# State-space and differential-attention mixer followed by a top-4 mixture of experts

A Trainium2 kernel in raw Bass, and a series of changes to it. Each change is traced through the code, then its result is given.

The kernel first mixes 256 tokens with a state-space branch and a differential-attention branch, then routes each token to 4 of 32 experts. Routed tokens are handled in blocks of 64 slots, and the tensor, scalar and vector engines each run their own loop over the same `blocks` passes, the sync engine over all but the first; the vector engine reads expert and first slot from `table_row`. In a pass the tensor engine adds bias and up-projection into `B[0]` and `B[1]`, scatters the previous block's `y_s` into `B[4]` to `B[7]`, transposes `selw` in `B[3]`, gathers the next block into `B[2]` and `B[3]`, and runs the down-projection into `B[3]`. The vector engine builds the one-hot matrices `selw` and `selg` and the gated product `act_s`, the scalar engine computes the sigmoid and empties banks into `xg`, `swT0`, `swT1`, `actT` and `y_s`, and the sync engine loads weights. In these loops only counting semaphores such as `xg_ps`, `glu_sb`, `act` and `ysb` order the engines, each compared with a value computed from the pass number `b`.

## The inputs

The reference program's inputs, by name, type and shape:

~~~text
x: float32 [1, 256, 1024]
norm1_g: float32 [1, 1024]
w_in: float32 [1, 1024, 4096]
b_gate: float32 [1, 2048]
ssm_a_re: float32 [1, 32, 64]
ssm_a_im: float32 [1, 32, 64]
ssm_log_dt: float32 [1, 32]
ssm_b_re: float32 [1, 32, 64, 16]
ssm_b_im: float32 [1, 32, 64, 16]
ssm_c_re: float32 [1, 32, 16, 64]
ssm_c_im: float32 [1, 32, 16, 64]
ssm_d: float32 [1, 512]
ssm_w_glu: float32 [1, 512, 512]
ssm_b_glu: float32 [1, 512]
q_norm_g: float32 [1, 64]
k_norm_g: float32 [1, 64]
lambda_q1: float32 [1, 64]
lambda_k1: float32 [1, 64]
lambda_q2: float32 [1, 64]
lambda_k2: float32 [1, 64]
subln_g: float32 [1, 128]
w_proj_ssm: float32 [1, 512, 1024]
w_proj_att: float32 [1, 512, 1024]
w_out: float32 [1, 1024, 1024]
norm2_g: float32 [1, 1024]
w_router: float32 [1, 1024, 32]
b_router: float32 [1, 32]
w_up: float32 [1, 32, 1024, 2048]
b_up: float32 [1, 32, 2048]
w_down: float32 [1, 32, 1024, 1024]
b_down: float32 [1, 32, 1024]
~~~

## The kernel

This version passes the check below. Parts that the changes do not touch are left out, as marked.

~~~python
import math
from contextlib import ExitStack
import concourse.bass as bass
from concourse import mybir
ALU = mybir.AluOpType
ACT = mybir.ActivationFunctionType
F32 = mybir.dt.float32
I32 = mybir.dt.int32
U32 = mybir.dt.uint32
AX = mybir.AxisListType.X
P = 128
D = 1024
TOK = 256
TT = TOK // P
KT = D // P
G, PS, H = 32, 64, 16
GG = G // 2
S = G * H
L = P // H
NC = TOK // L
HEADS, SUB = 4, 64
AW = HEADS * 2 * SUB
WIN = S + 3 * AW + 2 * D
CHUNK = 64
E, TOPK = 32, 4
SLOTS = 64
EXTRA = TOK * TOPK // (SLOTS + 1)
TABLE = E + EXTRA + 1
ALPHA, LIMIT, EPS = 1.702, 7.0, 1e-6
LAMBDA_INIT = 0.8 - 0.6 * math.exp(0.0)
BIG = 1e30
ROUND = 1.5 * 2.0 ** 23
# ... lines 33 to 35 left out
PIECE = 256
RING = 3
SEMS = """ident x_in a_in c_in b_in vec_in d_in lam_in dve_step pool_step x_sq x_var x_rs xn xT_ps xT dt
# ... lines 39 to 41 left out
 prob lam_e lam_n wt w_ps w_sb oT_ps o_sq o_ms o_var o_rs oT ps_ssm ps_att mixed h h_sq
 h_var h_rs hn hT_ps hT lg_ps lg_sb lgt_ps top_e top_x gw rk_ps gT_ps gT bd_in bias_ps table_out
 table_in table bup_z sel xg_ps xg swt_ps swT glu_sb sig act aT2_ps aT2 ysb scat up_used dn_used
 bup_used dsel fin fin_out wr_in g2_in loop_z u_turn wg bb_rep gated""".split()
def mixer_and_experts(nc, a, out):
    ctx = ExitStack()
    with ctx:
        KB = 256
        arena = ctx.enter_context(nc.sbuf_tensor("arena", [P, 207 * KB], F32))
        u_dram = nc.dram_tensor("u_scratch", (TOK, S), F32, kind="Internal").ap()
        table_dram = nc.dram_tensor("table_scratch", (P, 3), I32, kind="Internal").ap()
        def at(kb, *dims):
            n = 1
            for d in dims:
                n *= d
            o = int(kb * KB)
            v = arena[:, o:o + n]
            names = "abcd"[:len(dims)]
            if len(dims) > 1:
                v = v.rearrange(f"p ({' '.join(names)}) -> p {' '.join(names)}",
                                **{k: d for k, d in zip(names, dims)})
            return v
        up_w = at(0, KT, 2 * D)
        dn_w = at(64, KT, D)
        CW = 9 * H
        CR = at(0, GG, 2, CW)
        CI = at(18, GG, 2, CW)
        WR = at(36, GG, P)
        WI = at(44, GG, P)
        KK = at(36, G, P)
        WIN_M = at(52, GG, 2, P)
        MM = at(68, G, P)
        tA = at(68, GG, 9, H)
        tB = at(172, GG, 9, H)
        U = at(84, 8, 4, NC)
# ... lines 77 to 124 left out
        def sm(o, *dims):
            n = 1
            for d in dims:
                n *= d
            v = small[:, o:o + n]
            names = "abc"[:len(dims)]
            if len(dims) > 1:
                v = v.rearrange(f"p ({' '.join(names)}) -> p {' '.join(names)}",
                                **{k: d for k, d in zip(names, dims)})
            return v
# ... lines 135 to 163 left out
        act_s = at(134, 4 * P)
        glu_t = at(136, 4 * P)
        lin_t = at(138, 4 * P)
        sig_t = at(140, 4 * P)
        actT = at(142, 4, 2, SLOTS)
        y_s = at(144, 4 * P)
        selw = at(146, TT, P)
        swT0, swT1 = at(147, TT, P), at(148, TT, P)
# ... lines 172 to 192 left out
        B = [ctx.enter_context(nc.psum_tensor(f"bank{i}", [P, 512], F32)) for i in range(8)]
        s = {n: ctx.enter_context(nc.semaphore(n)) for n in SEMS}
        slot_in = [ctx.enter_context(nc.semaphore(f"slot{i}_in")) for i in range(RING)]
        up_in = [ctx.enter_context(nc.semaphore(f"up{i}_in")) for i in range(KT)]
        dn_in = [ctx.enter_context(nc.semaphore(f"dn{i}_in")) for i in range(KT // 2)]
        piece_used = ctx.enter_context(nc.semaphore("piece_used"))
        bup_in = ctx.enter_context(nc.semaphore("bup_in"))
# ... lines 200 to 220 left out
        def pv(i):
            return stream[i % RING].rearrange("p a b -> p (a b)").rearrange("p (q n) -> p q n", q=4)
        w_up, w_dn, b_up = a["w_up"][0], a["w_down"][0], a["b_up"][0]
        pairs = [(gg, g2) for gg in range(GG) for g2 in range(2)]
        def probs(u, sub):
            return prob[:, u % 2, :].rearrange("p (s k) -> p s k", s=2)[:, sub, 0:P * (u % 2 + 1)]
        block = ctx.enter_context(nc.Block())
        @block.sync
        def _(sp):
            sp.dma_start(hx, a["x"][0].rearrange("(t p) n -> p t n", p=P)).then_inc(s["x_in"], 16)
            for src, o in ((a["ssm_a_re"], 0), (a["ssm_a_im"], 1)):
                sp.dma_start(natA[0:GG, o, :], src[0].rearrange("(g t) p -> g (t p)", t=2))\
                  .then_inc(s["a_in"], 16)
            sp.dma_start(dts[0:GG], a["ssm_log_dt"][0].rearrange("(g t) -> g t", t=2))\
              .then_inc(s["a_in"], 16)
            for i in range(25):
                if i >= RING:
                    sp.wait_ge(piece_used, i - RING + 1)
                for dst, src in piece(i):
                    sp.dma_start(dst, src).then_inc(slot_in[i % RING], 16)
                if i == 16:
                    sp.wait_ge(s["y_ps"], 1)
                    sp.wait_ge(s["yT_ps"], 2)
                if i >= 16:
                    k = i - 16
                    if k < KT:
                        sp.dma_start(up_w[:, k, :], w_up[0, P * k:P * k + P, :]).then_inc(up_in[k], 16)
                    if k >= 5:
                        j = k - 5
                        sp.dma_start(dn_w[:, 2 * j:2 * j + 2, :],
                                     w_dn[0, 2 * P * j:2 * P * (j + 1), :].rearrange("(k p) n -> p k n", p=P))\
                          .then_inc(dn_in[j], 16)
            sp.wait_ge(s["bup_z"], 1)
            sp.dma_start(bup[0:1, :], b_up[0:1, :]).then_inc(bup_in, 16)
            sp.wait_ge(s["table_in"], 16)
            blocks = sp.value_load(table_row[0:1, 2:3], min_val=E, max_val=E + EXTRA)
            with sp.Fori(1, blocks) as b:
                e = sp.value_load(table_row[0:1, bass.ds(3 * b, 1)], min_val=0, max_val=E - 1)
                sp.wait_ge(s["bup_used"], b)
                sp.dma_start(bup[0:1, :], b_up[bass.ds(e, 1), :]).then_inc(bup_in, 16)
                for k in range(KT):
                    sp.wait_ge(s["up_used"], KT * b - KT + k + 1)
                    sp.dma_start(up_w[:, k, :],
                                 w_up[bass.ds(e, 1), P * k:P * k + P, :].rearrange("o p n -> p (o n)"))\
                      .then_inc(up_in[k], 16)
                for j in range(KT // 2):
                    sp.wait_ge(s["dn_used"], 4 * b - 4 + j + 1)
                    sp.dma_start(dn_w[:, 2 * j:2 * j + 2, :],
                                 w_dn[bass.ds(e, 1), 2 * P * j:2 * P * (j + 1), :]
                                 .rearrange("o (k p) n -> p (o k) n", p=P)).then_inc(dn_in[j], 16)
            for t in range(TT):
                for n in range(2):
                    sp.wait_ge(s["fin"], 2 * t + n + 1)
                    sp.dma_start(out[0, P * t:P * t + P, 512 * n:512 * n + 512],
                                 hx[:, t, 512 * n:512 * n + 512]).then_inc(s["fin_out"], 16)
            sp.wait_ge(s["fin_out"], 64)
        @block.gpsimd
        def _(pool):
# ... lines 279 to 286 left out
            def link(ins):
                steps[0] += 1
                ins.then_inc(s["pool_step"], 1)
                pool.wait_ge(s["pool_step"], steps[0])
# ... lines 291 to 322 left out
                             (g1, a["norm1_g"][0].rearrange("(k p) -> p k", p=P)),
                             (subg, a["subln_g"][0].rearrange("(p o) -> p o", o=1)),
                             (br_col[0:E], a["b_router"][0].rearrange("(p o) -> p o", o=1))):
                pool.dma_start(dst, src, allow_slow_non_contiguous=True).then_inc(s["vec_in"], 16)
            for t in range(4):
                pool.dma_start(bglu[32 * t:32 * t + 32],
                               a["ssm_b_glu"][0][P * t:P * t + P].rearrange("(q r) -> r q", q=4),
                               allow_slow_non_contiguous=True)\
                    .then_inc(s["vec_in"], 16)
            for t in range(2):
                pool.dma_start(qg[64 * t:64 * t + 64], a["q_norm_g"][0].rearrange("(p o) -> p o", o=1))\
                    .then_inc(s["vec_in"], 16)
                pool.dma_start(kg[64 * t:64 * t + 64], a["k_norm_g"][0].rearrange("(p o) -> p o", o=1))\
                    .then_inc(s["vec_in"], 16)
            for i, n in enumerate(("lambda_q1", "lambda_k1", "lambda_q2", "lambda_k2")):
                pool.dma_start(lamrow[:, i, :], a[n][0:1, :].to_broadcast([P, SUB])).then_inc(s["lam_in"], 16)
            pool.dma_start(dB.rearrange("p g h -> p (g h)"), a["ssm_d"][0:1, :].to_broadcast([P, S]))\
                .then_inc(s["d_in"], 16)
            pool.wait_ge(s["u_sb"], 2)
            pool.dma_start(u_dram.rearrange("(t p) n -> p t n", p=P), u_tm).then_inc(s["u_out"], 16)
            pool.wait_ge(s["u_out"], 16)
            for j in range(4):
                pool.dma_start(uc[32 * j:32 * j + 32],
                               u_dram[:, P * j:P * j + P].rearrange("(c s) n -> c s n", s=L))\
                    .then_inc(s["u_back"], 16)
            pool.wait_ge(s["win_t"], 1)
            pool.wait_ge(s["xT_ps"], 4)
            for dst, src in ((bbR, bbr), (bbI, bbi)):
                pool.tensor_copy(dst, src.unsqueeze(2).to_broadcast([P, GG, L, H])).then_inc(s["bb_rep"], 1)
            pool.memset(MM, 0.0).then_inc(s["m_zero"], 1)
            pool.wait_ge(s["m_zero"], 1)
            pool.wait_ge(s["kk_d"], 1)
            for t in range(L):
                pool.dma_start(MM[H * t:H * t + H, :, H * t:P], KK[H * t:H * t + H, :, 0:P - H * t])\
                    .then_inc(s["m_in"], 16)
            pool.wait_ge(s["s_prev"], 1)
            for t, lo in ((0, 64), (1, 0)):
                pool.tensor_copy(qz[lo:lo + 64, t], tq[lo:lo + 64].unsqueeze(1).to_broadcast([64, HEADS, TOK]))
                pool.tensor_copy(kz[lo:lo + 64, t], tk[lo:lo + 64].unsqueeze(1).to_broadcast([64, HEADS, TOK]))\
                    .then_inc(s["kz_fill"], 1)
                pool.wait_ge(s["kz_fill"], t + 1)
            pool.wait_ge(s["mixed"], 4)
            pool.dma_start(wr, a["w_router"][0].rearrange("(k p) n -> p k n", p=P)).then_inc(s["wr_in"], 16)
            pool.dma_start(g2b, a["norm2_g"][0:1, :].to_broadcast([P, D])).then_inc(s["g2_in"], 16)
            pool.wait_ge(piece_used, 25)
            pool.memset(bup, 0.0).then_inc(s["bup_z"], 1)
            pool.memset(bdn, 0.0)
            pool.memset(gwT, 0.0)
            pool.memset(y_s, 0.0)
            pool.memset(swT0, 0.0)
            link(pool.memset(swT1, 0.0))
            pool.dma_start(bdn[0:E, :], a["b_down"][0]).then_inc(s["bd_in"], 16)
            pool.memset(iota[:, 4 * SLOTS:], 4.0 * TOK).then_inc(s["loop_z"], 1)
            pool.wait_ge(s["table"], 1)
            pool.dma_start(table_dram, table_i[:, 0:3]).then_inc(s["table_out"], 16)
            pool.wait_ge(s["table_out"], 16)
            pool.dma_start(table_row[0:1, :], table_dram.rearrange("(o q) c -> o (q c)", o=1))\
                .then_inc(s["table_in"], 16)
        @block.tensor
        def _(pe):
            def piece_arrived(i):
                pe.wait_ge(slot_in[i % RING], 16 * sum(len(piece(j)) for j in range(i % RING, i + 1, RING)))
            def transposes(jobs):
                for dst, src in jobs:
                    last = pe.transpose(dst, src, ident[0:src.shape[0], 0:src.shape[0]])
                return last
            pe.wait_ge(s["ident"], 1)
            pe.wait_ge(s["aT_in"], 1)
            transposes([(B[4][:, GG * i:GG * i + GG], natA[0:GG, i, :]) for i in range(4)])\
                .then_inc(s["aT_ps"], 1)
            pe.wait_ge(s["c_in"], 64)
            for ri in range(2):
                transposes([(B[5 + ri][:, P * i:P * i + P], c_sb[:, ri, i].rearrange("p d n -> p (d n)"))
                            for i in range(4)]).then_inc(s["cT_ps"], 1)
            pe.wait_ge(s["xn"], 2)
            for t in range(TT):
                for half in range(2):
                    transposes([(B[2 * t + half][:, P * k:P * k + P],
                                 xn[:, t, P * (4 * half + k):P * (4 * half + k) + P]) for k in range(4)])\
                        .then_inc(s["xT_ps"], 1)
            pe.wait_ge(s["xT"], 4)
            def z_columns(first, banks):
                for i in (first, first + 1):
                    piece_arrived(i)
                    w, c = stream[i % RING], PIECE * (i - first)
                    for t in range(TT):
                        for k in range(KT):
                            last = pe.matmul(B[banks[t]][:, c:c + PIECE], xnT[:, k, P * t:P * t + P],
                                             w[:, k, :], start=(k == 0), stop=(k == KT - 1))
                    last.then_inc(piece_used, 1)
            z_columns(0, (0, 1))
            z_columns(2, (2, 3))
            pe.wait_ge(s["cp_ready"], 1)
            z_columns(4, (4, 5))
            z_columns(6, (6, 7))
            pe.wait_ge(s["win_t"], 1)
            pe.wait_ge(s["qk_tm"], 4)
# ... lines 420 to 509 left out
            def scores(u):
                h, t = units[u]
                if u >= 2:
                    pe.wait_ge(s["prob"], 2 * (u - 1))
                for sub in range(2):
                    last = pe.matmul(B[u % 2][:, TOK * sub:TOK * sub + P * (t + 1)],
                                     qz[:, sub, h, P * t:P * t + P], kz[:, sub, h, 0:P * (t + 1)],
                                     start=True, stop=True)
                last.then_inc(s["score"], 1)
            def turn_w(u):
                h, t = units[u]
                pe.wait_ge(s["wt"], u + 1)
                if u >= 2:
                    pe.wait_ge(s["w_sb"], u - 1)
                transposes([(B[2 + u % 2][:, P * j:P * j + P], wmix[:, u % 2, P * j:P * j + P])
                            for j in range(t + 1)]).then_inc(s["w_ps"], 1)
            def values(u):
                h, t = units[u]
                pe.wait_ge(s["w_sb"], u + 1)
                if u == 0:
                    pe.wait_ge(s["yT"], 2)
                for j in range(t + 1):
                    last = pe.matmul(B[4 + h // 2][:, TOK * (h % 2) + P * t:TOK * (h % 2) + P * t + P],
                                     v_tm[:, j, P * h:P * h + P], wTs[:, u % 2, j, :],
                                     start=(j == 0), stop=(j == t))
                last.then_inc(s["oT_ps"], 1)
# ... lines 536 to 602 left out
            pe.wait_ge(s["hT"], 4)
            pe.wait_ge(s["wr_in"], 16)
            for k in range(KT):
                last = pe.matmul(B[0][0:E, 0:TOK], wr[:, k, :], hT[:, k, :], start=(k == 0), stop=(k == KT - 1))
            last.then_inc(s["lg_ps"], 1)
            pe.wait_ge(s["lg_sb"], 1)
            transposes([(B[1][:, E * t:E * t + E], lgT[0:E, P * t:P * t + P]) for t in range(TT)])\
                .then_inc(s["lgt_ps"], 1)
            pe.wait_ge(s["gw"], 1)
            o = B[0][:, 256:256 + 3 * E]
            pe.matmul(o[:, 0:E], ltri, routed[:, 0, :], start=True, stop=True)
            pe.matmul(o[:, E:2 * E], ones, routed[:, 0, :], start=True, stop=False)
            pe.matmul(o[:, E:2 * E], ltri, routed[:, 1, :], start=False, stop=True)
            pe.matmul(o[:, 2 * E:], ones, routed[:, 0, :], start=True, stop=False)
            pe.matmul(o[:, 2 * E:], ones, routed[:, 1, :], start=False, stop=True).then_inc(s["rk_ps"], 1)
            transposes([(B[1][0:E, 128 + P * t:128 + P * t + P], gw[:, t, :]) for t in range(TT)])\
                .then_inc(s["gT_ps"], 1)
            pe.wait_ge(s["gT"], 1)
            pe.wait_ge(s["bd_in"], 16)
            for t in range(TT):
                for n in range(2):
                    last = pe.matmul(B[4 + 2 * t + n][:, :], gwT[:, P * t:P * t + P],
                                     bdn[:, 512 * n:512 * n + 512], start=True, stop=False,
                                     skip_group_check=True)
            last.then_inc(s["bias_ps"], 1)
            def gather(block_plus_1):
                pe.wait_ge(s["sel"], block_plus_1)
                for k in range(KT):
                    if k == 4:
                        pe.wait_ge(s["swT"], block_plus_1 - 1)
                    for t in range(TT):
                        last = pe.matmul(B[2 + k // 4][:, P * (k % 4):P * (k % 4) + P],
                                         hn[:, t, P * k:P * k + P], selg[:, t, :],
                                         start=(t == 0), stop=(t == TT - 1))
                    if k % 4 == 3:
                        last.then_inc(s["xg_ps"], 1)
            def scatter():
                for t in range(TT):
                    for n, sw in enumerate((swT0, swT1)):
                        last = pe.matmul(B[4 + 2 * t + n][:, :], sw[:, t, :], y_s, start=False, stop=False,
                                         skip_group_check=True)
                last.then_inc(s["scat"], 1)
            pe.wait_ge(s["table_in"], 16)
            blocks = pe.value_load(table_row[0:1, 2:3], min_val=E, max_val=E + EXTRA)
            pe.wait_ge(s["loop_z"], 1)
            gather(1)
            with pe.Fori(0, blocks) as b:
                pe.wait_ge(bup_in, 16 * b + 16)
                pe.wait_ge(s["glu_sb"], b)
                pe.wait_ge(s["xg"], 2 * b + 2)
                for n in range(2):
                    for h in range(2):
                        last = pe.matmul(B[n][64 * h:64 * h + 64, :], e0,
                                         bup[:, D * h + 512 * n:D * h + 512 * n + 512],
                                         start=True, stop=False, skip_group_check=True)
                last.then_inc(s["bup_used"], 1)
                for k in range(KT):
                    pe.wait_ge(up_in[k], 16 * b + 16)
                    for n in range(2):
                        for h in range(2):
                            last = pe.matmul(B[n][64 * h:64 * h + 64, :], xg[:, k, :],
                                             up_w[:, k, D * h + 512 * n:D * h + 512 * n + 512],
                                             start=False, stop=(k == KT - 1), skip_group_check=True)
                    last.then_inc(s["up_used"], 1)
                pe.wait_ge(s["ysb"], b)
                scatter()
                pe.wait_ge(s["dsel"], b + 1)
                transposes([(B[3][:, P * t:P * t + P], selw[:, t, :]) for t in range(TT)])\
                    .then_inc(s["swt_ps"], 1)
                gather_b = b + 2
                pe.wait_ge(s["sel"], gather_b)
                for k in range(KT):
                    if k == 4:
                        pe.wait_ge(s["swT"], b + 1)
                    for t in range(TT):
                        last = pe.matmul(B[2 + k // 4][:, P * (k % 4):P * (k % 4) + P],
                                         hn[:, t, P * k:P * k + P], selg[:, t, :],
                                         start=(t == 0), stop=(t == TT - 1))
                    if k % 4 == 3:
                        last.then_inc(s["xg_ps"], 1)
                pe.wait_ge(s["act"], b + 1)
                pe.wait_ge(s["xg"], 2 * b + 3)
                transposes([(B[2][:, P * j:P * j + P], act_s[:, P * j:P * j + P]) for j in range(4)])\
                    .then_inc(s["aT2_ps"], 1)
                pe.wait_ge(s["aT2"], b + 1)
                pe.wait_ge(s["xg"], 2 * b + 4)
                for k in range(KT):
                    if k % 2 == 0:
                        pe.wait_ge(dn_in[k // 2], 16 * b + 16)
                    for n in range(2):
                        last = pe.matmul(B[3][64 * n:64 * n + 64, :], actT[:, k % 4, k // 4, :],
                                         dn_w[:, k, 512 * n:512 * n + 512],
                                         start=(k == 0), stop=(k == KT - 1), skip_group_check=True)
                    if k % 2 == 1:
                        last.then_inc(s["dn_used"], 1)
            pe.wait_ge(s["ysb"], blocks)
            scatter()
        @block.scalar
        def _(act):
            act.wait_ge(s["a_in"], 48)
            act.activation(dts[0:GG], dts[0:GG], ACT.Exp).then_inc(s["dt"], 1)
            act.wait_ge(s["x_in"], 16)
            for t in range(TT):
                act.activation(xn[:, t, :], hx[:, t, :], ACT.Square, accum_out=xs[:, t:t + 1])\
                    .then_inc(s["x_sq"], 1)
            act.wait_ge(s["x_var"], 1)
            act.activation(xr, xs, ACT.Sqrt).then_inc(s["x_rs"], 1)
            act.wait_ge(s["trig"], 1)
            act.activation(mg[:, 0, :], pa[:, 2, :], ACT.Exp)
            act.activation(mg[:, 1, :], pa[:, 2, :], ACT.Exp, scale=float(L))
            act.activation(tr[:, 3, :], tr[:, 2, :], ACT.Sin)
            act.activation(tr[:, 4, :], tr[:, 1, :], ACT.Sin).then_inc(s["sincos"], 1)
            for t in range(TT):
                act.wait_ge(piece_used, 2)
                act.activation(u_tm[:, t, :], B[t][:, :], ACT.Copy).then_inc(s["u_sb"], 1)
            act.wait_ge(s["lam_e"], 1)
            act.activation(lamv[:, 0:2], lamv[:, 2:4], ACT.Exp).then_inc(s["lam_n"], 1)
            for n, dst in enumerate((q_tm, k_tm)):
                act.wait_ge(piece_used, 4 + 2 * n)
                for t in range(TT):
                    act.activation(dst[:, t, :], B[2 + 2 * n + t][:, :], ACT.Square)\
                        .then_inc(s["q_sq"], 1)
            act.wait_ge(piece_used, 8)
            for t in range(TT):
                act.activation(v_tm[:, t, :], B[6 + t][:, :], ACT.Copy).then_inc(s["v_sb"], 1)
            act.wait_ge(s["qk_var"], 1)
            act.activation(qv, qv, ACT.Sqrt).then_inc(s["qk_rs"], 1)
            for f in range(8):
                act.wait_ge(s["wT_ps"], f + 1)
                act.activation(WIN_M[:, 2 * f:2 * f + 2].rearrange("p a b c -> p (a b c)"),
                               B[4 + f % 4][:, :], ACT.Copy).then_inc(s["wT_sb"], 1)
            act.wait_ge(s["u_back"], 64)
            act.activation(uc2.rearrange("p r s h -> p s r h"), uc.rearrange("p s (r h) -> p s r h", h=H),
                           ACT.Copy).then_inc(s["u_turn"], 1)
            for f in range(8):
                act.wait_ge(s["kk_ps"], f + 1)
                act.activation(KK[:, 4 * f:4 * f + 4].rearrange("p a b -> p (a b)"),
                               B[4 + f % 4][:, :], ACT.Copy).then_inc(s["kk_sb"], 1)
            for m in range(2):
                act.wait_ge(s["U_ps"], m + 1)
                act.activation(U[:, 4 * m:4 * m + 4].rearrange("p a b c -> p (a b c)"),
                               B[4 + m][:, :], ACT.Copy).then_inc(s["U_sb"], 1)
            for m in range(2):
                act.wait_ge(s["st_ps"], m + 1)
# ... lines 747 to 749 left out
            def gate(n):
                f = n // 2
                act.wait_ge(piece_used, 9 + f)
                act.activation(gates[:, n, :], B[f % 4][:, TOK * (n % 2):TOK * (n % 2) + TOK],
                               ACT.Sigmoid, bias=bgate[:, n:n + 1]).then_inc(s["gate_sb"], 1)
# ... lines 755 to 780 left out
            def softmax(u):
                t = u % 2
                act.wait_ge(s["smax"], u + 1)
                if u >= 2:
                    act.wait_ge(s["wt"], u - 1)
                for sub in range(2):
                    act.activation(probs(u, sub), B[u % 2][:, TOK * sub:TOK * sub + P * (t + 1)], ACT.Exp,
                                   bias=nmx[:, u % 2, sub:sub + 1], scale=SUB ** -0.5,
                                   accum_out=rsum[:, u % 2, sub:sub + 1]).then_inc(s["prob"], 1)
            def turned(u):
                t = u % 2
                act.wait_ge(s["w_ps"], u + 1)
                if u >= 2:
                    act.wait_ge(s["oT_ps"], u - 1)
                act.activation(wTs[:, u % 2, 0:t + 1, :].rearrange("p a b -> p (a b)"),
                               B[2 + u % 2][:, 0:P * (t + 1)], ACT.Copy).then_inc(s["w_sb"], 1)
            def glu_sigmoid():
                for q in range(4):
                    if q == 0:
                        act.wait_ge(s["glu_ps"], 1)
                    if q == 2:
                        act.wait_ge(piece_used, 17)
                    act.activation(ge1[:, 2 * q:2 * q + 2].rearrange("p a b c -> p (a b c)"),
                                   B[6 + q // 2][:, TOK * (q % 2):TOK * (q % 2) + TOK],
                                   ACT.Sigmoid, bias=bglu[:, q:q + 1]).then_inc(s["glu_s"], 1)
            softmax(0)
            softmax(1)
            for u in range(8):
                turned(u)
                if u + 2 < 8:
                    softmax(u + 2)
            glu_sigmoid()
            for m in range(2):
                act.wait_ge(s["oT_ps"], 4 * m + 4)
                act.activation(o2[:, 2 * m:2 * m + 2, :].rearrange("p a b -> p (a b)"), B[4 + m][:, :],
                               ACT.Square).then_inc(s["o_sq"], 1)
            act.wait_ge(s["o_var"], 1)
            act.activation(o_rs, o_rs, ACT.Sqrt).then_inc(s["o_rs"], 1)
            for t in range(TT):
                act.wait_ge(s["h"], 2 * t + 2)
                act.activation(hn[:, t, :], hx[:, t, :], ACT.Square, accum_out=xs[:, t:t + 1])\
                    .then_inc(s["h_sq"], 1)
            act.wait_ge(s["h_var"], 1)
            act.activation(xr, xs, ACT.Sqrt).then_inc(s["h_rs"], 1)
            for t in range(TT):
                for half in range(2):
                    act.wait_ge(s["hT_ps"], 2 * t + half + 1)
                    act.activation(hT[:, 4 * half:4 * half + 4, P * t:P * t + P],
                                   B[4 + 2 * t + half][:, :].rearrange("p (k n) -> p k n", k=4),
                                   ACT.Copy).then_inc(s["hT"], 1)
            act.wait_ge(s["top_e"], 1)
            for t in range(TT):
                act.activation(top_w[:, t, 0:TOPK], top_v[:, t, 0:TOPK], ACT.Exp,
                               bias=xs[:, t:t + 1], accum_out=xr[:, t:t + 1]).then_inc(s["top_x"], 1)
            def gathered(n):
                act.activation(xg[:, 4 * n:4 * n + 4, :],
                               B[2 + n][:, :].rearrange("p (k c) -> p k c", k=4)[:, :, 0:SLOTS],
                               ACT.Copy).then_inc(s["xg"], 1)
            act.wait_ge(s["table_in"], 16)
            blocks = act.value_load(table_row[0:1, 2:3], min_val=E, max_val=E + EXTRA)
            for n in range(2):
                act.wait_ge(s["xg_ps"], n + 1)
                gathered(n)
            with act.Fori(0, blocks) as b:
                act.wait_ge(s["glu_sb"], b + 1)
                act.activation(sig_t, glu_t, ACT.Sigmoid, scale=ALPHA).then_inc(s["sig"], 1)
                act.wait_ge(s["swt_ps"], b + 1)
                act.activation(swT0[0:64].rearrange("p a b -> p (a b)"), B[3][0:64, 0:2 * P], ACT.Copy)
                act.activation(swT1[64:P].rearrange("p a b -> p (a b)"), B[3][64:P, 0:2 * P], ACT.Copy)\
                    .then_inc(s["swT"], 1)
                for n in range(2):
                    act.wait_ge(s["xg_ps"], 2 * b + 3 + n)
                    gathered(n)
                act.wait_ge(s["aT2_ps"], b + 1)
                act.activation(actT.rearrange("p a b c -> p (a b c)"), B[2][:, :], ACT.Copy)\
                    .then_inc(s["aT2"], 1)
                act.wait_ge(s["dn_used"], 4 * b + 4)
                act.activation(y_s, B[3][:, :], ACT.Copy).then_inc(s["ysb"], 1)
        @block.vector
        def _(dve):
            steps = [0]
            def link(ins):
                steps[0] += 1
                ins.then_inc(s["dve_step"], 1)
                dve.wait_ge(s["dve_step"], steps[0])
            TTo, TS, STT = dve.tensor_tensor, dve.tensor_scalar, dve.scalar_tensor_tensor
            dve.wait_ge(s["dt"], 1)
            dtb = dts[0:GG].unsqueeze(2).to_broadcast([GG, 2, PS])
            for i in range(2):
                last = TTo(natA[0:GG, 2 + i, :].rearrange("p (t n) -> p t n", t=2),
                           natA[0:GG, i, :].rearrange("p (t n) -> p t n", t=2), dtb, ALU.mult)
            last.then_inc(s["aT_in"], 1)
            dve.wait_ge(s["x_sq"], 2)
            link(TS(xs, xs, 1.0 / D, EPS, ALU.mult, ALU.add))
            dve.reciprocal(xs, xs).then_inc(s["x_var"], 1)
            dve.wait_ge(s["x_rs"], 1)
            for t in range(TT):
                TS(xn[:, t, :], hx[:, t, :], xr[:, t:t + 1], None, ALU.mult).then_inc(s["xn"], 1)
            dve.wait_ge(s["vec_in"], 16 * 12)
            for t in range(TT):
                for half in range(2):
                    dve.wait_ge(s["xT_ps"], 2 * t + half + 1)
                    TTo(xnT[:, 4 * half:4 * half + 4, P * t:P * t + P],
                        B[2 * t + half][:, :].rearrange("p (k n) -> p k n", k=4),
                        g1[:, 4 * half:4 * half + 4].unsqueeze(2).to_broadcast([P, 4, P]), ALU.mult)\
                        .then_inc(s["xT"], 1)
            dve.wait_ge(s["aT_ps"], 1)
            link(dve.tensor_copy(pa.rearrange("p a b -> p (a b)"), B[4][:, 0:4 * GG]))
            kk, r, rc = tr[:, 0, :], tr[:, 1, :], tr[:, 2, :]
            sn, cs = tr[:, 4, :], tr[:, 3, :]
            link(TS(kk, pa[:, 3, :], 1 / (2 * math.pi), ROUND, ALU.mult, ALU.add))
            link(TS(kk, kk, ROUND, None, ALU.subtract))
            link(STT(r, kk, -TWO_PI_1, pa[:, 3, :], ALU.mult, ALU.add))
# ... lines 894 to 919 left out
            def per_pair(v, n):
                return v.unsqueeze(2).to_broadcast([P, GG, n])
# ... lines 922 to 951 left out
            def four(v, n, e):
                return v.unsqueeze(2).to_broadcast([P, GG, n, H]) if e else \
                    v.unsqueeze(3).to_broadcast([P, GG, n, H])
# ... lines 955 to 1067 left out
            def row_max(u):
                t = u % 2
                dve.wait_ge(s["score"], u + 1)
                if u >= 2:
                    dve.wait_ge(s["prob"], 2 * (u - 1))
                link(dve.tensor_reduce(smx[:, u % 2, :], B[u % 2][:, :].rearrange("p (s k) -> p s k", s=2)
                                       [:, :, 0:P * (t + 1)], AX, ALU.max))
                TS(nmx[:, u % 2, :], smx[:, u % 2, :], -SUB ** -0.5, None, ALU.mult).then_inc(s["smax"], 1)
            def difference(u):
                t = u % 2
                dve.wait_ge(s["prob"], 2 * u + 2)
                link(dve.reciprocal(rinv[:, u % 2, :], rsum[:, u % 2, :]))
                link(TTo(rinv[:, u % 2, 1:2], rinv[:, u % 2, 1:2], lamv[:, 4:5], ALU.mult))
                if u >= 2:
                    dve.wait_ge(s["w_ps"], u - 1)
                wu = wmix[:, u % 2, 0:P * (t + 1)]
                link(TS(wu, probs(u, 1), rinv[:, u % 2, 1:2], None, ALU.mult))
                STT(wu, probs(u, 0), rinv[:, u % 2, 0:1], wu, ALU.mult, ALU.add).then_inc(s["wt"], 1)
# ... lines 1086 to 1149 left out
            dve.wait_ge(s["top_x"], 2)
            link(dve.reciprocal(xr, xr))
            for t in range(TT):
                last = TS(top_w[:, t, 0:TOPK], top_w[:, t, 0:TOPK], xr[:, t:t + 1], None, ALU.mult)
            link(last)
            pick = lgT.rearrange("p (t e k) -> p t e k", t=TT, k=TOPK)
            for t in range(TT):
                for k in range(TOPK):
                    last = TS(pick[:, t, :, k], iota[:, 0:E], top_f[:, t, k:k + 1], top_w[:, t, k:k + 1],
                              ALU.is_equal, ALU.mult)
            link(last)
            link(dve.tensor_reduce(gw, pick, AX, ALU.add))
            TS(routed, gw, 0.0, None, ALU.is_gt).then_inc(s["gw"], 1)
            dve.wait_ge(s["rk_ps"], 1)
            o = B[0][:, 256:256 + 3 * E]
            link(STT(rank.rearrange("p t e -> p (t e)"), o[:, 0:TT * E], 1.0,
                     routed.rearrange("p t e -> p (t e)"), ALU.add, ALU.mult))
            TS(rank, rank, 1.0, None, ALU.subtract)
            link(dve.tensor_copy(cnt, o[:, 2 * E:]))
            dve.wait_ge(s["loop_z"], 1)
            dve.wait_ge(s["gT_ps"], 1)
            dve.tensor_copy(gwT[0:E], B[1][0:E, 128:128 + TOK]).then_inc(s["gT"], 1)
            link(TS(ovf, cnt, float(SLOTS), None, ALU.is_gt))
            link(STT(ovf, cnt, 2.0 * SLOTS, ovf, ALU.is_gt, ALU.add))
            link(STT(ovf, cnt, 3.0 * SLOTS, ovf, ALU.is_gt, ALU.add))
            link(dve.tensor_tensor_scan(cum, ones[:, 0:E], ovf, 0.0, ALU.mult, ALU.add))
            link(TS(before, cum, iop, None, ALU.is_le))
            dve.tensor_reduce(tabf[:, 0:1], before, AX, ALU.add)
            link(TTo(ovt, before, ovf, ALU.mult))
            link(dve.tensor_reduce(tabf[:, 1:2], ovt, AX, ALU.add))
            link(TS(tabf[:, 3:4], iop, 0.0, None, ALU.is_lt))
            link(TS(tabf[:, 4:5], iop, float(E), tabf[:, 3:4], ALU.add, ALU.mult))
            link(TTo(tabf[:, 0:1], tabf[:, 0:1], tabf[:, 4:5], ALU.add))
            link(TS(tabf[:, 0:1], tabf[:, 0:1], float(E - 1), None, ALU.min))
            link(TTo(tabf[:, 1:2], iop, tabf[:, 1:2], ALU.subtract))
            link(TS(tabf[:, 1:2], tabf[:, 1:2], 1.0, float(SLOTS), ALU.add, ALU.mult))
            link(TS(tabf[:, 3:4], tabf[:, 3:4], -1.0, 1.0, ALU.mult, ALU.add))
            link(TTo(tabf[:, 1:2], tabf[:, 1:2], tabf[:, 3:4], ALU.mult))
            link(TS(tabf[:, 1:2], tabf[:, 1:2], 0.0, 3.0 * SLOTS, ALU.max, ALU.min))
            link(TS(tabf[:, 2:3], cum[:, E - 1:E], float(E), None, ALU.add))
            dve.tensor_copy(table_i[:, 0:3], tabf[:, 0:3]).then_inc(s["table"], 1)
            def one_hot(dst, e, first, weighted):
                for t in range(TT):
                    last = TS(dst[:, t, :].rearrange("p (d n) -> p d n", d=2),
                              iota[:, bass.ds(first, SLOTS)].unsqueeze(1).to_broadcast([P, 2, SLOTS]),
                              rank[:, t, bass.ds(e, 1)], gw[:, t, bass.ds(e, 1)] if weighted else None,
                              ALU.is_equal, *((ALU.mult,) if weighted else ()))
                return last
            one_hot(selg, 0, 0, False).then_inc(s["sel"], 1)
            dve.wait_ge(s["table_in"], 16)
            blocks = dve.value_load(table_row[0:1, 2:3], min_val=E, max_val=E + EXTRA)
            with dve.Fori(0, blocks) as b:
                e = dve.value_load(table_row[0:1, bass.ds(3 * b, 1)], min_val=0, max_val=E - 1)
                first = dve.value_load(table_row[0:1, bass.ds(3 * b + 1, 1)], min_val=0, max_val=3 * SLOTS)
                e_next = dve.value_load(table_row[0:1, bass.ds(3 * b + 3, 1)], min_val=0, max_val=E - 1)
                first_next = dve.value_load(table_row[0:1, bass.ds(3 * b + 4, 1)], min_val=0,
                                            max_val=3 * SLOTS)
                dve.wait_ge(s["swt_ps"], b)
                one_hot(selw, e, first, True).then_inc(s["dsel"], 1)
                dve.wait_ge(s["xg_ps"], 2 * b + 2)
                one_hot(selg, e_next, first_next, False).then_inc(s["sel"], 1)
                dve.wait_ge(s["up_used"], KT * b + KT)
                for n in range(2):
                    v = B[n][:, :].rearrange("p (j two) -> p two j", two=2)
                    TS(glu_t[:, 256 * n:256 * n + 256], v[:, 0, :], LIMIT, None, ALU.min)
                    last = TS(lin_t[:, 256 * n:256 * n + 256], v[:, 1, :], LIMIT, -LIMIT, ALU.min, ALU.max)
                last.then_inc(s["glu_sb"], 1)
                dve.wait_ge(s["glu_sb"], b + 1)
                STT(lin_t, lin_t, 1.0, glu_t, ALU.add, ALU.mult).then_inc(s["gated"], 1)
                dve.wait_ge(s["gated"], b + 1)
                dve.wait_ge(s["sig"], b + 1)
                TTo(act_s, lin_t, sig_t, ALU.mult).then_inc(s["act"], 1)
            dve.wait_ge(s["scat"], blocks + 1)
            for t in range(TT):
                for n in range(2):
                    TTo(hx[:, t, 512 * n:512 * n + 512], hx[:, t, 512 * n:512 * n + 512],
                        B[4 + 2 * t + n][:, :], ALU.add).then_inc(s["fin"], 1)
_INS = ["x", "norm1_g", "w_in", "b_gate", "ssm_a_re", "ssm_a_im", "ssm_log_dt", "ssm_b_re", "ssm_b_im",
        "ssm_c_re", "ssm_c_im", "ssm_d", "ssm_w_glu", "ssm_b_glu", "q_norm_g", "k_norm_g", "lambda_q1",
        "lambda_k1", "lambda_q2", "lambda_k2", "subln_g", "w_proj_ssm", "w_proj_att", "w_out", "norm2_g",
        "w_router", "b_router", "w_up", "b_up", "w_down", "b_down"]
def kernel(**inputs):
    import numpy as np
    import concourse.bacc as bacc
    from concourse.bass_utils import run_bass_kernel_spmd
    nc = bacc.Bacc("TRN2", target_bir_lowering=False, num_devices=1)
    arrays, aps = {}, {}
    for name in _INS:
        v = np.ascontiguousarray(inputs[name])
        arrays[f"in_{name}"] = v
        aps[name] = nc.dram_tensor(f"in_{name}", v.shape, mybir.dt.from_np(v.dtype), kind="ExternalInput").ap()
    out = nc.dram_tensor("out_y", (1, TOK, D), F32, kind="ExternalOutput").ap()
    mixer_and_experts(nc, aps, out)
    r = run_bass_kernel_spmd(nc, [arrays], core_ids=[0])
    return r.results[0]["out_y"]
~~~

## The check

Each version is built for the chip and then run in the instruction-level simulator with its race detector on. The run must end, and the outputs must be finite and agree with the reference within bounds. A version can fail by a data race (a PSUM bank conflict among them), a semaphore race, a deadlock, NaN or inf, wrong values, a read of memory that it has not written, or a refusal by the build. The simulator fills memory that was never written with NaN and refuses most reads of bytes that still belong to an earlier tile.

## Change 1, to the kernel above

~~~diff
--- before.py
+++ after.py
@@ -1204,9 +1204,8 @@
                 e_next = dve.value_load(table_row[0:1, bass.ds(3 * b + 3, 1)], min_val=0, max_val=E - 1)
                 first_next = dve.value_load(table_row[0:1, bass.ds(3 * b + 4, 1)], min_val=0,
                                             max_val=3 * SLOTS)
-                dve.wait_ge(s["swt_ps"], b)
+                dve.wait_ge(s["xg_ps"], 2 * b + 2)
                 one_hot(selw, e, first, True).then_inc(s["dsel"], 1)
-                dve.wait_ge(s["xg_ps"], 2 * b + 2)
                 one_hot(selg, e_next, first_next, False).then_inc(s["sel"], 1)
                 dve.wait_ge(s["up_used"], KT * b + KT)
                 for n in range(2):
~~~

The change makes the vector engine wait for `xg_ps` at `2 * b + 2`, instead of `swt_ps` at `b`, before it writes `selw`; `selg` is written after the same wait. Two things are to be checked: whether that count of `xg_ps` guarantees that the previous pass's transposes have finished reading `selw`, and whether the tensor engine can reach that count without needing `dsel` at `b + 1`.

`gather(1)` adds 2 to `xg_ps`, at `k == 3` and `k == 7`, and each pass's gather adds 2 more. The count reaches `2 * b + 2` only with the last gather matmul of pass b - 1, or of `gather(1)` when b is 0. The transposes reading `selw` in that pass stand ahead of that gather. The Trainium skill's TensorE page makes a transpose a matmul and has matmuls complete in program order, so `selw` has been read. In pass 0 no transpose of `selw` has run. The same gather reads `selg`, so that write is covered too.

In pass b - 1 the transposes wait for `dsel` at b, and the gather for `sel` at b + 1 and `swT` at b. The vector engine's pass b - 1 supplies `dsel` and `sel`. `swT` needs `swt_ps` at b, from those transposes, and `glu_sb` at b, given once `up_used` is `8 * b`, counted by matmuls ahead of the gather. `dsel` at b + 1 is first needed behind this gather, in pass b, so no circle forms.

Verdict: it passes the check.

Result: the version passed the check.

## Change 2, on top of change 1

This one passes the check and is taken as given; some later changes start from it.

~~~diff
--- before.py
+++ after.py
@@ -368,7 +368,7 @@
             pool.memset(bup, 0.0).then_inc(s["bup_z"], 1)
             pool.memset(bdn, 0.0)
             pool.memset(gwT, 0.0)
-            pool.memset(y_s, 0.0)
+            pool.memset(y_s, 0.0).then_inc(s["ysb"], 1)
             pool.memset(swT0, 0.0)
             link(pool.memset(swT1, 0.0))
             pool.dma_start(bdn[0:E, :], a["b_down"][0]).then_inc(s["bd_in"], 16)
@@ -648,7 +648,7 @@
             gather(1)
             with pe.Fori(0, blocks) as b:
                 pe.wait_ge(bup_in, 16 * b + 16)
-                pe.wait_ge(s["glu_sb"], b)
+                pe.wait_ge(s["glu_sb"], b + 1)
                 pe.wait_ge(s["xg"], 2 * b + 2)
                 for n in range(2):
                     for h in range(2):
@@ -664,7 +664,7 @@
                                              up_w[:, k, D * h + 512 * n:D * h + 512 * n + 512],
                                              start=False, stop=(k == KT - 1), skip_group_check=True)
                     last.then_inc(s["up_used"], 1)
-                pe.wait_ge(s["ysb"], b)
+                pe.wait_ge(s["ysb"], b + 1)
                 scatter()
                 pe.wait_ge(s["dsel"], b + 1)
                 transposes([(B[3][:, P * t:P * t + P], selw[:, t, :]) for t in range(TT)])\
@@ -695,7 +695,7 @@
                                          start=(k == 0), stop=(k == KT - 1), skip_group_check=True)
                     if k % 2 == 1:
                         last.then_inc(s["dn_used"], 1)
-            pe.wait_ge(s["ysb"], blocks)
+            pe.wait_ge(s["ysb"], blocks + 1)
             scatter()
         @block.scalar
         def _(act):
@@ -842,7 +842,7 @@
                 act.wait_ge(s["xg_ps"], n + 1)
                 gathered(n)
             with act.Fori(0, blocks) as b:
-                act.wait_ge(s["glu_sb"], b + 1)
+                act.wait_ge(s["glu_sb"], b + 2)
                 act.activation(sig_t, glu_t, ACT.Sigmoid, scale=ALPHA).then_inc(s["sig"], 1)
                 act.wait_ge(s["swt_ps"], b + 1)
                 act.activation(swT0[0:64].rearrange("p a b -> p (a b)"), B[3][0:64, 0:2 * P], ACT.Copy)
@@ -1195,6 +1195,8 @@
                               rank[:, t, bass.ds(e, 1)], gw[:, t, bass.ds(e, 1)] if weighted else None,
                               ALU.is_equal, *((ALU.mult,) if weighted else ()))
                 return last
+            dve.wait_ge(s["gT"], 1)
+            dve.memset(glu_t[:, 0:1], 0.0).then_inc(s["glu_sb"], 1)
             one_hot(selg, 0, 0, False).then_inc(s["sel"], 1)
             dve.wait_ge(s["table_in"], 16)
             blocks = dve.value_load(table_row[0:1, 2:3], min_val=E, max_val=E + EXTRA)
@@ -1213,7 +1215,7 @@
                     TS(glu_t[:, 256 * n:256 * n + 256], v[:, 0, :], LIMIT, None, ALU.min)
                     last = TS(lin_t[:, 256 * n:256 * n + 256], v[:, 1, :], LIMIT, -LIMIT, ALU.min, ALU.max)
                 last.then_inc(s["glu_sb"], 1)
-                dve.wait_ge(s["glu_sb"], b + 1)
+                dve.wait_ge(s["glu_sb"], b + 2)
                 STT(lin_t, lin_t, 1.0, glu_t, ALU.add, ALU.mult).then_inc(s["gated"], 1)
                 dve.wait_ge(s["gated"], b + 1)
                 dve.wait_ge(s["sig"], b + 1)
~~~

## Change 3, to the kernel above

~~~diff
--- before.py
+++ after.py
@@ -1195,6 +1195,8 @@
                               rank[:, t, bass.ds(e, 1)], gw[:, t, bass.ds(e, 1)] if weighted else None,
                               ALU.is_equal, *((ALU.mult,) if weighted else ()))
                 return last
+            dve.wait_ge(s["gT"], 1)
+            dve.memset(glu_t[:, 0:1], 0.0).then_inc(s["glu_sb"], 1)
             one_hot(selg, 0, 0, False).then_inc(s["sel"], 1)
             dve.wait_ge(s["table_in"], 16)
             blocks = dve.value_load(table_row[0:1, 2:3], min_val=E, max_val=E + EXTRA)
~~~

The change adds a wait on `gT` and a memset of `glu_t[:, 0:1]` that increments `glu_sb` before the loop, and leaves every wait on `glu_sb` as printed. Two things are to be checked: whether the matmuls into `B[0]` and `B[1]` start only after the previous pass's contents are read, and whether the `ACT.Sigmoid` into `sig_t` starts only after the current pass's `glu_t` is written.

The memset leaves `glu_sb` at 1, and pass b's `last.then_inc(s["glu_sb"], 1)` then brings it to b + 2. The tensor engine's wait at b is met before pass b - 1 writes `glu_t`, but another wait orders the banks. In pass b - 1 that engine waits for `act` at b, which comes from the `TTo` behind all four `TS` reads of `B[0]` and `B[1]` on VectorE's strict FIFO queue. The first place holds.

In pass 0 the scalar engine's `act.wait_ge(s["glu_sb"], b + 1)` asks for 1, which the memset alone supplies. `ACT.Sigmoid` then reads all 512 columns of `glu_t`. The `TS` that writes `glu_t[:, 0:256]` waits for `up_used` at 8; those matmuls wait for `xg` at 2, which covers the two `gathered` copies and not the activation behind them.

Read and write of `glu_t` are therefore unordered, a data race. The vector engine's own `glu_sb` wait is met early as well and leaves its `STT` unordered with the `TS` writes, but that `STT` stands behind this `TS` in the queue and is met later.

Verdict: it fails with a data race.

Result: the version failed with a data race.

~~~text
RaceCondition: Single-core race (core 0)
WRITE(arena) without proper synchronization with prior op READ(arena) which is Activation instruction #110, but this WRITE is only synchronized with Activation instructions through #109.
Prior Instruction I-1597 : ACT Activation wait:S[glu_sb]>=R[Activation_tmp_1594] out=[dt.float32@arena_set+35840:[[52992, 128], [1, 512]]] in=[dt.float32@arena_set+34816:[[52992, 128], [1, 512]], 0, 1.702, 0] func=ActivationFunctionType.Sigmoid  update:S[sig]++1
[cut]
~~~

## Change 4, to the kernel above

~~~diff
--- before.py
+++ after.py
@@ -368,7 +368,7 @@
             pool.memset(bup, 0.0).then_inc(s["bup_z"], 1)
             pool.memset(bdn, 0.0)
             pool.memset(gwT, 0.0)
-            pool.memset(y_s, 0.0)
+            pool.memset(y_s, 0.0).then_inc(s["ysb"], 1)
             pool.memset(swT0, 0.0)
             link(pool.memset(swT1, 0.0))
             pool.dma_start(bdn[0:E, :], a["b_down"][0]).then_inc(s["bd_in"], 16)
~~~

The change makes the gpsimd memset of `y_s` increment `ysb`, and leaves the tensor engine's waits on `ysb` as printed. Two things are to be checked: whether each `scatter()`, the one after the loop included, reads `y_s` only after the scalar engine has copied the preceding block's result there, and whether the transposes into `B[3]` start only after that copy has read the bank.

The memset of `y_s` stands ahead of the one that signals `loop_z`, so `ysb` is 1 when the tensor engine enters its loop. The scalar engine's copy into `y_s` in pass b brings it to b + 2. `blocks` is at least `E`, 32, so a pass 1 runs, and its `pe.wait_ge(s["ysb"], b)` asks for 1, which the memset has given. Of the scalar engine's pass 0, the tensor engine has waited only for `swT`, `xg` at 4 and `aT2` at 1, all signalled ahead of the `y_s` copy. `scatter()` in pass 1 can read `y_s` while pass 0's copy writes it, a data race. After the loop, `blocks` is likewise reached without the last copy.

The transposes into `B[3]` follow that `scatter()` with only `dsel` at 2 between. The vector engine gives that count after `swt_ps` at 1, without any wait for the `y_s` copy, so the bank is unprotected as well. The `scatter()` read comes earlier in the queue and is met first.

Verdict: it fails with a data race.

Result: the version failed with a data race.

~~~text
RaceCondition: Single-core race (core 0)
READ(arena) without proper synchronization with prior op WRITE(arena) which is Activation instruction #116, but this READ is only synchronized with Activation instructions through #115.
Prior Instruction I-1618 : ACT Activation wait:S[dn_used]>=R[Activation_tmp_1615] out=[dt.float32@arena_set+36864:[[52992, 128], [1, 512]]] in=[dt.float32@bank3_set:[[512, 128], [1, 512]], 0, 1, 0] func=ActivationFunctionType.Copy  update:S[ysb]++1
Current Instruction I-1298 :  PE Matmult wait:S[ysb]>=R[PE_PE___fori_1237_i_snap_1240] out=[dt.float32@bank4_set:[[512, 128], [1, 512]]] in=[dt.float32@arena_set+36864:[[52992, 128], [1, 512]], dt.float32@arena_set+37632:[[52992, 128], [1, 128]]] start_tensor_calc=False stop_tensor_calc=False tile_size=(128, 128) tile_position=(0, 0) 
~~~

## Change 5, on top of change 2

~~~diff
--- before.py
+++ after.py
@@ -664,7 +664,7 @@
                                              up_w[:, k, D * h + 512 * n:D * h + 512 * n + 512],
                                              start=False, stop=(k == KT - 1), skip_group_check=True)
                     last.then_inc(s["up_used"], 1)
-                pe.wait_ge(s["ysb"], b + 1)
+                pe.wait_ge(s["ysb"], b)
                 scatter()
                 pe.wait_ge(s["dsel"], b + 1)
                 transposes([(B[3][:, P * t:P * t + P], selw[:, t, :]) for t in range(TT)])\
@@ -1206,8 +1206,9 @@
                 e_next = dve.value_load(table_row[0:1, bass.ds(3 * b + 3, 1)], min_val=0, max_val=E - 1)
                 first_next = dve.value_load(table_row[0:1, bass.ds(3 * b + 4, 1)], min_val=0,
                                             max_val=3 * SLOTS)
+                dve.wait_ge(s["swt_ps"], b)
+                one_hot(selw, e, first, True).then_inc(s["dsel"], 1)
                 dve.wait_ge(s["xg_ps"], 2 * b + 2)
-                one_hot(selw, e, first, True).then_inc(s["dsel"], 1)
                 one_hot(selg, e_next, first_next, False).then_inc(s["sel"], 1)
                 dve.wait_ge(s["up_used"], KT * b + KT)
                 for n in range(2):
@@ -1215,7 +1216,7 @@
                     TS(glu_t[:, 256 * n:256 * n + 256], v[:, 0, :], LIMIT, None, ALU.min)
                     last = TS(lin_t[:, 256 * n:256 * n + 256], v[:, 1, :], LIMIT, -LIMIT, ALU.min, ALU.max)
                 last.then_inc(s["glu_sb"], 1)
-                dve.wait_ge(s["glu_sb"], b + 2)
+                dve.wait_ge(s["glu_sb"], b + 1)
                 STT(lin_t, lin_t, 1.0, glu_t, ALU.add, ALU.mult).then_inc(s["gated"], 1)
                 dve.wait_ge(s["gated"], b + 1)
                 dve.wait_ge(s["sig"], b + 1)
~~~

The change lowers by one the in-loop `ysb` wait before `scatter()` and the vector engine's own `glu_sb` wait, and puts the `swt_ps` wait back before `selw` is written. Two things are to be checked: whether `scatter()` in each pass reads `y_s` only after the previous block's copy into it, and whether the `STT` on `lin_t` starts only after both halves of `glu_t` and `lin_t` are written.

`ysb` is 1 from the memset of `y_s` and b + 2 after the copy of pass b. In pass 1 the lowered wait asks for 1, which the memset supplies, while `aT2` and `xg` cover only scalar work ahead of pass 0's copy. From pass 1 on, the loop's `scatter()` is not ordered behind the preceding pass's copy into `y_s`. The restored `swt_ps` wait at b does cover the transposes that read `selw`.

The memset of `glu_t[:, 0:1]` sets `glu_sb` to 1 before the loop. In pass 0 four `TS` instructions write the halves of `glu_t` and `lin_t`, and the last raises the count to 2. The wait before the `STT` now asks for 1 and passes at once. The Trainium skill's VectorE page measures stale reads between consecutive vector instructions with no semaphore, so queue order does not protect the read.

The `STT` reads `lin_t` unordered with the `TS` writes, a data race. It is met first: the tensor engine enters pass 1 only after `act` at 1, from the `TTo` behind this `STT`.

Verdict: it fails with a data race.

Result: the version failed with a data race.

~~~text
RaceCondition: Single-core race (core 0)
READ(arena) without proper synchronization with prior op WRITE(arena) which is DVE instruction #344, but this READ is only synchronized with DVE instructions through #338.
Prior Instruction I-2326 : DVE TensorScalarPtr out=[dt.float32@arena_set+35328:[[52992, 128], [1, 256]]] in=[dt.float32@bank0_set+1:[[512, 128], [2, 256]], 7, -7] op0=AluOpType.min reverse0=False op1=AluOpType.max reverse1=False apply_transpose=False is_tensor_scalar_addr=False is_scalar_tensor_tensor=False is_tensor_tensor_scan=False negate_second_output=False 
[cut]
~~~

## Change 6, on top of change 2

~~~diff
--- before.py
+++ after.py
@@ -648,7 +648,7 @@
             gather(1)
             with pe.Fori(0, blocks) as b:
                 pe.wait_ge(bup_in, 16 * b + 16)
-                pe.wait_ge(s["glu_sb"], b + 1)
+                pe.wait_ge(s["glu_sb"], b)
                 pe.wait_ge(s["xg"], 2 * b + 2)
                 for n in range(2):
                     for h in range(2):
~~~

The change lowers the tensor engine's `glu_sb` wait at the top of the loop from `b + 1` to `b`. Two things are to be checked: whether the vector engine's reads of `B[0]` and `B[1]` for `rank`, `cnt` and `gwT` end before the first pass's `bup` matmuls, and whether its reads for `glu_t` and `lin_t` end before the next pass's `bup` matmuls.

In pass 0 the lowered wait asks for 0 and holds nothing back. The `STT` into `rank` and the copy into `cnt` read `B[0]`, and each is wrapped in `link`, so both are complete before the vector engine goes on. The copy into `gwT` reads `B[1]` and increments `gT`. The tensor engine runs `pe.wait_ge(s["gT"], 1)` ahead of its bias matmuls, which precede the loop. The first `bup` matmuls stand behind that wait, so all three reads have ended.

`glu_sb` is 1 after the memset and b + 2 after pass b's last `TS`. In pass b + 1 the lowered wait asks for b + 1, which is met before pass b's `TS` reads, so it does not order them. Another wait does: in pass b the tensor engine runs `pe.wait_ge(s["act"], b + 1)`. The vector engine reaches the `TTo` that signals it only after its own `glu_sb` wait at b + 2, behind all four `TS` reads. The next `bup` matmuls follow in the tensor queue.

Verdict: it passes the check.

Result: the version passed the check.

## Change 7, on top of change 2

~~~diff
--- before.py
+++ after.py
@@ -842,7 +842,7 @@
                 act.wait_ge(s["xg_ps"], n + 1)
                 gathered(n)
             with act.Fori(0, blocks) as b:
-                act.wait_ge(s["glu_sb"], b + 2)
+                act.wait_ge(s["glu_sb"], b + 1)
                 act.activation(sig_t, glu_t, ACT.Sigmoid, scale=ALPHA).then_inc(s["sig"], 1)
                 act.wait_ge(s["swt_ps"], b + 1)
                 act.activation(swT0[0:64].rearrange("p a b -> p (a b)"), B[3][0:64, 0:2 * P], ACT.Copy)
~~~

The change lowers the scalar engine's `glu_sb` wait before `ACT.Sigmoid` from `b + 2` to `b + 1`. Two things are to be checked: whether the previous pass's `TTo` into `act_s` has finished reading `sig_t` before the activation overwrites it, and whether both halves of the current pass's `glu_t` are written before the activation reads them.

The `TTo` of pass b - 1 reads `sig_t` and raises `act` to b. The tensor engine waits for that count before transposing `act_s`, and those transposes raise `aT2_ps` to b. The scalar engine waits for `aT2_ps` at b in pass b - 1, ahead of its copy into `actT`, and so ahead of the `ACT.Sigmoid` of pass b. `sig_t` is free when it is overwritten; in pass 0 no such `TTo` has run.

The memset of `glu_t[:, 0:1]` leaves `glu_sb` at 1, and the four `TS` of pass 0 bring it to 2. The lowered wait asks for 1 in pass 0, so the activation may read all 512 columns of `glu_t` before any of these `TS` has run. The `TS` into `glu_t[:, 0:256]` waits for `up_used` at 8; the matmuls that count it wait for `xg` at 2, which covers the two `gathered` copies but not the activation after them.

Nothing orders that write against the activation's read, so they race on `glu_t`, and `sig_t` need not hold this block's gate.

Verdict: it fails with a data race.

Result: the version failed with a data race.

~~~text
RaceCondition: Single-core race (core 0)
WRITE(arena) without proper synchronization with prior op READ(arena) which is Activation instruction #110, but this WRITE is only synchronized with Activation instructions through #109.
Prior Instruction I-1599 : ACT Activation wait:S[glu_sb]>=R[Activation_tmp_1596] out=[dt.float32@arena_set+35840:[[52992, 128], [1, 512]]] in=[dt.float32@arena_set+34816:[[52992, 128], [1, 512]], 0, 1.702, 0] func=ActivationFunctionType.Sigmoid  update:S[sig]++1
[cut]
~~~
